# A change to a kernel

A Trainium2 kernel in Tile. Each change is traced through the code before it is run; then its result is given, and at the end why.

## The reference

~~~python
import math
import jax, jax.numpy as jnp
from jax import lax
import numpy as np
D_MODEL = 1024
BATCH = 1
SEQ = 1024
DEPTH = 2
N_MIXERS = 2
EXPAND = 2
E = EXPAND * D_MODEL
A_HEADS = 4
A_DH = E // A_HEADS
A_CONV = 4
QKV_BLOCK = 4
CHUNK = 64
B_CONV = 3
PLE_DIM = 256
N_A = (DEPTH + 1) // 2
N_B = DEPTH // 2
ALPHA = (2.0 * DEPTH) ** 0.25
BETA = (8.0 * DEPTH) ** -0.25
LN_EPS = 1e-5
GN_EPS = 1e-6
kernel_name = "hybrid_mlstm_shortconv_deepnorm"
def _layer_norm(x, g, b):
    xf = x.astype(jnp.float32)
    mu = jnp.mean(xf, axis=-1, keepdims=True)
    var = jnp.mean(jnp.square(xf - mu), axis=-1, keepdims=True)
    y = (xf - mu) * lax.rsqrt(var + LN_EPS) * g.astype(jnp.float32) + b.astype(jnp.float32)
    return y.astype(x.dtype)
def _causal_dwconv(u, w):
    K = w.shape[0]
    return lax.conv_general_dilated(
        u, w[:, None, :].astype(u.dtype), window_strides=(1,), padding=[(K - 1, 0)],
        dimension_numbers=("NWC", "WIO", "NWC"), feature_group_count=u.shape[-1])
def _blockdiag(u, w):
    g, blk, _ = w.shape
    ub = u.reshape(u.shape[:-1] + (g, blk))
    return jnp.einsum("bsgi,gio->bsgo", ub, w.astype(u.dtype)).reshape(u.shape)
def _mlstm_cell(q, k, v, i_pre, f_pre):
    Bsz, S, _ = q.shape
    nc = S // CHUNK
    def heads(t):
        return t.astype(jnp.float32).reshape(Bsz, nc, CHUNK, A_HEADS, A_DH).transpose(1, 0, 3, 2, 4)
    def gates(t):
        return t.astype(jnp.float32).reshape(Bsz, nc, CHUNK, A_HEADS).transpose(1, 0, 3, 2)
    qh = heads(q)
    kh = heads(k) * (A_DH ** -0.5)
    vh = heads(v)
    ig = gates(i_pre)
    lf = jax.nn.log_sigmoid(gates(f_pre))
    causal = jnp.tril(jnp.ones((CHUNK, CHUNK), dtype=bool))
    def body(carry, xs):
        C, n, m = carry
        qc, kc, vc, igc, lfc = xs
        a = jnp.cumsum(lfc, axis=-1)
        Dm = a[..., :, None] - a[..., None, :] + igc[..., None, :]
        Dm = jnp.where(causal, Dm, -jnp.inf)
        g = a + m[..., None]
        mj = jnp.maximum(g, jnp.max(Dm, axis=-1))
        sc = jnp.einsum("bhjd,bhsd->bhjs", qc, kc) * jnp.exp(Dm - mj[..., None])
        inter = jnp.exp(g - mj)
        num = jnp.einsum("bhjs,bhsd->bhjd", sc, vc) \
            + inter[..., None] * jnp.einsum("bhjk,bhvk->bhjv", qc, C)
        den = jnp.sum(sc, axis=-1) + inter * jnp.einsum("bhjk,bhk->bhj", qc, n)
        h = num / jnp.maximum(jnp.abs(den), jnp.exp(-mj))[..., None]
        aL = a[..., -1]
        ws = aL[..., None] - a + igc
        m_new = jnp.maximum(aL + m, jnp.max(ws, axis=-1))
        decay = jnp.exp(ws - m_new[..., None])
        carry_scale = jnp.exp(aL + m - m_new)
        C_new = carry_scale[..., None, None] * C + jnp.einsum("bhsv,bhsk->bhvk", vc * decay[..., None], kc)
        n_new = carry_scale[..., None] * n + jnp.einsum("bhs,bhsk->bhk", decay, kc)
        return (C_new, n_new, m_new), h
    init = (jnp.zeros((Bsz, A_HEADS, A_DH, A_DH), jnp.float32),
            jnp.zeros((Bsz, A_HEADS, A_DH), jnp.float32),
            jnp.zeros((Bsz, A_HEADS), jnp.float32))
    _, hs = lax.scan(body, init, (qh, kh, vh, ig, lf))
    return hs.transpose(1, 0, 3, 2, 4).reshape(Bsz, S, A_HEADS, A_DH)
def _mlstm_branch(x, w_in, conv_w, conv_b, w_q, w_k, w_v, b_i, b_f, gn_w, skip, w_out):
    Bsz, S, _ = x.shape
    proj = x @ w_in.astype(x.dtype)
    xm, o_pre, z, gts = jnp.split(proj, [E, 2 * E, 3 * E], axis=-1)
    i_pre = gts[..., :A_HEADS] + b_i.astype(x.dtype)
    f_pre = gts[..., A_HEADS:] + b_f.astype(x.dtype)
    xc = jax.nn.silu(_causal_dwconv(xm, conv_w) + conv_b.astype(x.dtype))
    q = _blockdiag(xc, w_q)
    k = _blockdiag(xc, w_k)
    v = _blockdiag(xm, w_v)
    h = _mlstm_cell(q, k, v, i_pre, f_pre)
    mu = jnp.mean(h, axis=-1, keepdims=True)
    var = jnp.mean(jnp.square(h - mu), axis=-1, keepdims=True)
    hn = ((h - mu) * lax.rsqrt(var + GN_EPS)).reshape(Bsz, S, E) * gn_w.astype(jnp.float32)
    y = (jax.nn.sigmoid(o_pre.astype(jnp.float32)) * hn
         + skip.astype(jnp.float32) * xc.astype(jnp.float32)) * jax.nn.silu(z.astype(jnp.float32))
    return y.astype(x.dtype) @ w_out.astype(x.dtype)
def _shortconv_branch(x, w_in, conv_w, w_out):
    proj = x @ w_in.astype(x.dtype)
    bg, cg, hx, z = jnp.split(proj, 4, axis=-1)
    u = _causal_dwconv(cg * hx, conv_w)
    y = jax.nn.silu(z) * bg * u
    return y @ w_out.astype(x.dtype)
def setup_inputs(seed: int = 0) -> dict:
    key = jax.random.key(seed)
    ks = jax.random.split(key, 24)
    nrm = jax.random.normal
    f32 = jnp.float32
    return {
        "x": nrm(ks[0], (BATCH, SEQ, D_MODEL), f32),
        "p": nrm(ks[1], (DEPTH, BATCH, SEQ, PLE_DIM), f32),
        "a_w_in": nrm(ks[2], (N_A, D_MODEL, 3 * E + 2 * A_HEADS), f32) * D_MODEL ** -0.5,
        "a_conv_w": nrm(ks[3], (N_A, A_CONV, E), f32) * A_CONV ** -0.5,
        "a_conv_b": 0.01 * nrm(ks[4], (N_A, E), f32),
        "a_w_q": nrm(ks[5], (N_A, E // QKV_BLOCK, QKV_BLOCK, QKV_BLOCK), f32) * QKV_BLOCK ** -0.5,
        "a_w_k": nrm(ks[6], (N_A, E // QKV_BLOCK, QKV_BLOCK, QKV_BLOCK), f32) * QKV_BLOCK ** -0.5,
        "a_w_v": nrm(ks[7], (N_A, E // QKV_BLOCK, QKV_BLOCK, QKV_BLOCK), f32) * QKV_BLOCK ** -0.5,
        "a_b_i": 0.1 * nrm(ks[8], (N_A, A_HEADS), f32),
        "a_b_f": jnp.linspace(3.0, 6.0, A_HEADS, dtype=f32)[None, :] + 0.1 * nrm(ks[9], (N_A, A_HEADS), f32),
        "a_gn_w": 1.0 + 0.02 * nrm(ks[10], (N_A, E), f32),
        "a_skip": 1.0 + 0.02 * nrm(ks[11], (N_A, E), f32),
        "a_w_out": nrm(ks[12], (N_A, E, D_MODEL), f32) * (E ** -0.5) * BETA,
        "b_w_in": nrm(ks[13], (N_B, D_MODEL, 4 * E), f32) * D_MODEL ** -0.5,
        "b_conv_w": nrm(ks[14], (N_B, B_CONV, E), f32) * B_CONV ** -0.5,
        "b_w_out": nrm(ks[15], (N_B, E, D_MODEL), f32) * (E ** -0.5) * BETA,
        "ln_g": 1.0 + 0.02 * nrm(ks[16], (DEPTH, D_MODEL), f32),
        "ln_b": 0.02 * nrm(ks[17], (DEPTH, D_MODEL), f32),
        "ple_w": nrm(ks[18], (DEPTH, PLE_DIM, D_MODEL), f32) * PLE_DIM ** -0.5,
        "ple_gate_w": nrm(ks[19], (DEPTH, D_MODEL, D_MODEL), f32) * D_MODEL ** -0.5,
    }
def reference(x, p, a_w_in, a_conv_w, a_conv_b, a_w_q, a_w_k, a_w_v, a_b_i, a_b_f, a_gn_w,
              a_skip, a_w_out, b_w_in, b_conv_w, b_w_out, ln_g, ln_b, ple_w, ple_gate_w):
    for i in range(DEPTH):
        j = i // N_MIXERS
        if i % N_MIXERS == 0:
            y = _mlstm_branch(x, a_w_in[j], a_conv_w[j], a_conv_b[j], a_w_q[j], a_w_k[j], a_w_v[j],
                              a_b_i[j], a_b_f[j], a_gn_w[j], a_skip[j], a_w_out[j])
        else:
            y = _shortconv_branch(x, b_w_in[j], b_conv_w[j], b_w_out[j])
        x = _layer_norm(ALPHA * x + y, ln_g[i], ln_b[i])
        gate = jax.nn.sigmoid(x @ ple_gate_w[i].astype(x.dtype))
        x = x + gate * (p[i].astype(x.dtype) @ ple_w[i].astype(x.dtype))
    return x
_drawn_inputs = setup_inputs
def setup_inputs(seed=0):
    import zlib
    import numpy as np
    out = dict(_drawn_inputs(seed))
    spreads = {}
    factors = {'a_conv_b': 8.0, 'a_b_i': 64.0, 'a_gn_w': 47.093, 'a_skip': 43.168}
    for name, (base, spread) in spreads.items():
        noise = np.random.default_rng([zlib.crc32(name.encode()), seed]).standard_normal(out[name].shape)
        drawn = base * np.exp(spread * noise) if base else spread * noise
        out[name] = __import__('jax').numpy.asarray(drawn.astype(out[name].dtype))
    for name, factor in factors.items():
        out[name] = (out[name] * factor).astype(out[name].dtype)
    return out
~~~

## The kernel

This version passes the check below. Parts that the changes do not touch are left out, as marked.

~~~python
import math
from contextlib import ExitStack
import concourse.bass as bass
import concourse.tile as tile
from concourse import mybir
from concourse._compat import with_exitstack
F32 = mybir.dt.float32
F32R = mybir.dt.float32r
AF = mybir.ActivationFunctionType
ALU = mybir.AluOpType
P = 128
HALF = 512
SEQ = 1024
DM = 1024
E = 2048
HEADS = 4
CTH = 4
ALPHA = 4.0 ** 0.25
LN_EPS = 1e-5
GN_EPS = 1e-6
FAR = 1.0e30
SLOTS = 98
WARM = 10
GATE_WAITS = (1, 2, 3)
EARLY = "XXXOXO"
PACE = 2.6
SETTLE = 3
AHEAD = {"load": 4, "split": 2}
LATE = {"load": 4, "split": 2}
@with_exitstack
def trunk(ctx: ExitStack, tc: tile.TileContext, I, out: bass.AP):
    nc = tc.nc
    cp = ctx.enter_context(tc.tile_pool(name="const", bufs=1))
    sl = ctx.enter_context(tc.tile_pool(name="slots", bufs=SLOTS))
    sm = ctx.enter_context(tc.tile_pool(name="small", bufs=4))
    ps = ctx.enter_context(tc.tile_pool(name="psum", bufs=8, space=bass.MemoryType.PSUM))
    dr = ctx.enter_context(tc.tile_pool(name="scratch", bufs=1, space=bass.MemoryType.DRAM))
    count = [0]
    part = ["a"]
    def slot(dt=F32):
        count[0] += 1
        return sl.tile([P, HALF], dt, tag="s", name=f"{part[0]}_{count[0]}")
    def bank(dt=F32):
        count[0] += 1
        return ps.tile([P, HALF], dt, tag="p", name=f"P{part[0]}_{count[0]}")
    def small(shape, tag):
        count[0] += 1
        return sm.tile(shape, F32, tag=tag, name=f"{tag}{count[0]}")
    def const(shape, name):
        return cp.tile(shape, F32, name=name)
    mm = nc.tensor.matmul
    def split(src, hi_on, lo_on):
        hi, lo = slot(F32R), slot(F32R)
        if hi_on == "act":
            nc.scalar.copy(hi, src)
        else:
            nc.vector.tensor_copy(hi, src)
        (nc.vector if lo_on == "dve" else nc.gpsimd).tensor_tensor(
            out=lo, in0=src, in1=hi.bitcast(F32), op=ALU.subtract)
        return hi, lo
    def cols(j, n=P):
        return slice(j * n, (j + 1) * n)
    def three(acc, lhs, rhs, first, last):
        (lh, ll), (rh, rl) = lhs, rhs
        mm(acc, lh, rh, start=first, stop=False)
        mm(acc, lh, rl, start=False, stop=False)
        mm(acc, ll, rh, start=False, stop=last)
    xcdram = dr.tile([16, 2, P, HALF], F32, name="xcdram")
    ydram = dr.tile([16, 2, P, HALF], F32, name="ydram")
    mdram = dr.tile([32, P], F32, name="mdram")
    x2dram = dr.tile([8, 2, P, HALF], F32, name="x2dram")
    stream = []
    WA, WB = I["wa"], I["wb"]
    for h in range(HEADS):
        nx, no = 0, 0
        for what in EARLY + "O" * (CTH - EARLY.count("O")):
            if what == "X":
                stream += [("wx", WA[CTH * h + nx, j]) for j in range(2)]
                nx += 1
            else:
                for n in (1, 2):
                    stream += [("wa", WA[16 * n + CTH * h + no, j]) for j in range(2)]
                no += 1
    for h in range(2):
        for c in range(2):
            for k in range(16):
                if c == 0:
                    stream.append(("ya", ydram[k, h]))
                stream.append(("woa", I["woa"][cols(k), cols(c, HALF)]))
    for h in range(2):
        for c in range(8):
            stream += [("wga", I["wga"][c, j]) for j in range(2)]
    for c in range(16):
        for n in (1, 2, 3, 0):
            stream += [("wb", WB[16 * n + c, j]) for j in range(2)]
    for h in range(2):
        for c in range(2):
            for k in range(16):
                stream.append(("wob", I["wob"][cols(k), cols(c, HALF)]))
    for h in range(2):
        for c in range(8):
            stream += [("wgb", I["wgb"][c, j]) for j in range(2)]
    raws, splits = {}, {}
    pos = {"raw": 0, "split": 0, "take": 0}
    ahead = {"load": 4, "split": 2}
    def fetch_one(i):
        if i not in raws:
            raws[i] = slot()
            nc.sync.dma_start(raws[i], stream[i][1])
    def split_one(i):
        fetch_one(i)
        if i not in splits:
            splits[i] = split(raws[i], "act", "dve")
            raws[i] = None
    def prepare(n):
        while pos["split"] < min(pos["take"] + n, len(stream)):
            split_one(pos["split"])
            pos["split"] += 1
    def fetch(n):
        while pos["raw"] < min(pos["take"] + n, len(stream)):
            fetch_one(pos["raw"])
            pos["raw"] += 1
    def take(kind):
        i = pos["take"]
        assert stream[i][0] == kind, (stream[i][0], kind)
        prepare(1 + ahead["split"])
        pos["take"] += 1
        fetch(ahead["load"])
        got = splits[i]
        splits[i] = None
        return got
    def take2(kind):
        return [take(kind), take(kind)]
    def step(gen, n=1):
        return all([next(gen, "end") != "end" for _ in range(n)])
    def drain(gen):
        for _ in gen:
            pass
    xsplit = [[None] * 2 for _ in range(8)]
    def load_x(k, h):
        raw = slot()
        nc.sync.dma_start(raw, I["xt"][cols(k), cols(h, HALF)])
        xsplit[k][h] = split(raw, "act", "dve")
    part[0] = "start"
    warm = cp.tile([P, HALF], mybir.dt.bfloat16, name="warm")
    nc.vector.memset(warm, 0.0)
    acc = bank()
    for n in range(WARM):
        mm(acc, warm[:, :P], warm, start=(n == 0), stop=(n == WARM - 1))
    split_one(0)
    load_x(0, 0)
    split_one(2)
    for k in (1, 2, 3):
        load_x(k, 0)
    split_one(1)
    load_x(4, 0)
    split_one(3)
    for k in (5, 6, 7):
        load_x(k, 0)
    pos["split"] = 4
    cpack = const([P, sum(n for _, n in PACK)], "cpack")
    gpack = slot()[:, :320]
    where = {}
    for key, n in PACK:
        o = sum(m for _, m in PACK[:len(where)])
        where[key] = cpack[:, o:o + n]
    ident, mask = where["ident"], where["mask"]
    convw = where["convw"].rearrange("p (a b) -> p a b", b=4)
    wv = where["wv"].rearrange("p (a b c) -> p a b c", b=4, c=4)
    bconvw = where["bconvw"].rearrange("p (a b) -> p a b", b=3)
    convb, gnw, skip = (where[k] for k in ("convb", "gnw", "skip"))
    lng, lnb = (where[k].rearrange("p (a b) -> p a b", b=8) for k in ("lng", "lnb"))
# ... lines 173 to 175 left out
    for k in range(8):
        load_x(k, 1)
        if k == 3:
            nc.sync.dma_start(cpack, I["cpack"])
            nc.sync.dma_start(gpack, I["gpack"])
    ones = const([P, P], "ones")
    nc.gpsimd.memset(ones, 1.0)
    mhalf = const([P, 4], "mhalf")
    nc.gpsimd.memset(mhalf, -0.5)
    identr = cp.tile([P, P], F32R, name="identr")
    mean = cp.tile([P, P], F32R, name="mean")
    onesr = cp.tile([P, P], F32R, name="onesr")
    qk = const([P, 4, 4, 4], "qk")
    wghl = cp.tile([P, 8, 16], F32R, name="wghl")
    def prepare_constants():
        nc.vector.tensor_copy(identr, ident)
        nc.vector.tensor_copy(onesr, ones)
        nc.vector.tensor_scalar(out=mean, in0=ones, scalar1=1.0 / DM, scalar2=None, op0=ALU.mult)
        prod = slot()[:, :256].rearrange("p (h a b c) -> p h a b c", h=4, b=4, c=4)
        for hd in range(HEADS):
            nc.vector.tensor_tensor(out=prod[:, hd], in0=wq[:, hd].unsqueeze(2).to_broadcast([P, 4, 4, 4]),
                                    in1=wk[:, hd].unsqueeze(1).to_broadcast([P, 4, 4, 4]), op=ALU.mult)
            nc.vector.tensor_reduce(out=qk[:, hd], in_=prod[:, hd], axis=mybir.AxisListType.X, op=ALU.add)
        nc.vector.tensor_scalar(out=qk, in0=qk, scalar1=512.0 ** -0.5, scalar2=None, op0=ALU.mult)
        nc.vector.tensor_copy(wghl[:, :, 0:8], wgt)
        nc.vector.tensor_tensor(out=wghl[:, :, 8:16], in0=wgt, in1=wghl[:, :, 0:8].bitcast(F32), op=ALU.subtract)
    def in_groups(ws, rhs, h, mid=None):
        accs = [bank() for _ in ws]
        for k in range(8):
            if k == 4 and mid is not None:
                mid()
            for acc, w in zip(accs, ws):
                hi, lo = w[k // 4]
                three(acc, (hi[:, cols(k % 4)], lo[:, cols(k % 4)]), rhs[k][h], k == 0, k == 7)
        return accs
    def in_group(w, rhs, h, mid=None):
        return in_groups([w], rhs, h, mid)[0]
    def transposed(parts):
        got = []
        for n in range(2):
            tp = bank(F32R)
            for j in range(4):
                nc.tensor.transpose(tp[:, cols(j)], parts[j][n], identr)
            got.append(tp.bitcast(F32))
        return got
    G = {}
    def gates():
        grow = [slot()[:16, :], slot()[:16, :]]
        for h in range(2):
            acc = bank()[:16, :]
            for k in range(8):
                for n in range(2):
                    mm(acc, wghl[:, k, :], xsplit[k][h][n], start=(k == 0 and n == 0), stop=(k == 7 and n == 1))
            nc.scalar.activation(grow[h], acc, AF.Identity, bias=where["bif"][:16, 0:1])
        yield
        gp = bank()
        for t in range(8):
            nc.tensor.transpose(gp[:, t * 16:(t + 1) * 16], grow[t // 4][:, cols(t % 4)], ident[:16, :16])
        gpv = gp[:, :128].rearrange("p (t g) -> p t g", g=16)
        gt = const([P, 8, 8], "gt")
        nc.vector.tensor_copy(gt, gpv[:, :, 0:8])
        nc.vector.tensor_tensor(out=gt, in0=gt, in1=gpv[:, :, 8:16], op=ALU.add)
        gi, gf = gt[:, :, 0:4], gt[:, :, 4:8]
        shp = [P, 8, 4]
        nabs, e1, u, lf = (const(shp, n) for n in ("nabs", "e1", "u1", "lf"))
        nc.vector.scalar_tensor_tensor(out=nabs, in0=gf, scalar=-1.0, in1=gf, op0=ALU.mult, op1=ALU.min)
        nc.scalar.activation(e1, nabs, AF.Exp)
        nc.vector.tensor_scalar(out=u, in0=e1, scalar1=1.0, scalar2=None, op0=ALU.add)
        ln = const(shp, "ln")
        nc.scalar.activation(ln, u, AF.Ln)
        du = const(shp, "du")
        nc.vector.scalar_tensor_tensor(out=du, in0=u, scalar=-1.0, in1=e1, op0=ALU.add, op1=ALU.subtract)
        nc.vector.reciprocal(u, u)
        nc.vector.tensor_tensor(out=du, in0=du, in1=u, op=ALU.mult)
        nc.vector.tensor_tensor(out=ln, in0=ln, in1=du, op=ALU.subtract)
        nc.vector.scalar_tensor_tensor(out=lf, in0=gf, scalar=0.0, in1=ln, op0=ALU.min, op1=ALU.subtract)
        yield
        ap_ = bank()
        lf2 = lf.rearrange("p t h -> p (t h)")
        mm(ap_[:, 0:32], triu, lf2, start=True, stop=True)
        mm(ap_[:, 32:64], ones, lf2, start=True, stop=True)
        at = const([P, 2, 8, 4], "at")
        nc.vector.tensor_copy(at.rearrange("p a t h -> p (a t h)"), ap_[:, :64])
        aloc, tot = at[:, 0], at[:, 1]
        b = const(shp, "bs")
        nc.vector.tensor_tensor(out=b, in0=gi, in1=aloc, op=ALU.subtract)
        yield
        bp = bank()
        nc.tensor.transpose(bp[:32, :P], b.rearrange("p t h -> p (t h)"), ident)
        br = slot()[:32, :P]
# ... lines 266 to 268 left out
        yield
        clp = bank()
        mm(clp[:, :32], cm[:, P - 1:P].to_broadcast([32, P]), ident[:32, :32], start=True, stop=True)
        cl = const([P, 8, 4], "cl")
        nc.vector.tensor_copy(cl.rearrange("p t h -> p (t h)"), clp[:, :32])
        mst = const([P, 8, 4], "mst")
        nc.vector.memset(mst[:, 0, :], 0.0)
        for h in range(HEADS):
            nc.vector.tensor_tensor_scan(out=mst[:, 1:8, h], data0=cl[:, 0:7, h], data1=tot[:, 0:7, h],
                                         initial=0.0, op0=ALU.max, op1=ALU.add)
        ws = const(shp, "ws")
        nc.vector.tensor_tensor(out=ws, in0=b, in1=tot, op=ALU.add)
        et = const([P, 8, 8, 4], "et")
        for j in range(1, 8):
            if j >= 2:
                nc.vector.tensor_tensor(out=et[:, j, 0:j - 1, :], in0=et[:, j - 1, 0:j - 1, :],
                                        in1=tot[:, j - 1:j, :].to_broadcast([P, j - 1, 4]), op=ALU.add)
            nc.vector.tensor_copy(et[:, j, j - 1, :], ws[:, j - 1, :])
        yield
# ... lines 288 to 301 left out
        nc.scalar.activation(expnm, mj, AF.Exp, scale=-1.0)
        G.update(b=b, et=et, expnm=expnm)
    def taps(dst, src, before, weights, n):
        for d in range(1, n):
            tap = weights[:, n - 1 - d:n - d]
            nc.vector.scalar_tensor_tensor(out=dst[:, d:], in0=src[:, :HALF - d], scalar=tap,
                                           in1=dst[:, d:], op0=ALU.mult, op1=ALU.add)
            if before is not None:
                nc.vector.scalar_tensor_tensor(out=dst[:, :d], in0=before[:, HALF - d:], scalar=tap,
                                               in1=dst[:, :d], op0=ALU.mult, op1=ALU.add)
    for hd in range(HEADS):
# ... lines 313 to 316 left out
        qt = [[None] * 4 for _ in range(2)]
        def mix(dst, c, src, w):
            for o in range(4):
                if c == 0:
                    dst[o] = slot()
                    nc.vector.tensor_scalar(out=dst[o], in0=src, scalar1=w[:, c, o:o + 1], scalar2=None, op0=ALU.mult)
                else:
                    nc.vector.scalar_tensor_tensor(out=dst[o], in0=src, scalar=w[:, c, o:o + 1], in1=dst[o],
                                                   op0=ALU.mult, op1=ALU.add)
# ... lines 326 to 354 left out
        def advance():
            gen = work.pop(0)
            cost = next(gen, None)
            if cost is not None:
                work.insert(min(1, len(work)), gen)
            return cost or 0.0
        def tick():
            credit[0] = min(credit[0], 0.0) + PACE
            while work and credit[0] > 0:
                credit[0] -= advance()
        def start_conv(c, h, acc):
            cv = conv(c, h, acc)
            next(cv)
            work.append(cv)
        side = gates() if hd == 0 else iter(())
        place = [0]
        def between():
            if place[0] not in GATE_WAITS:
                step(side)
            place[0] += 1
            tick()
# ... lines 376 to 391 left out
        def queries(h):
            q = []
            for o in range(4):
                q.append(split(qt[h][o], "act", "dve"))
                qt[h][o] = None
                if o % 2:
                    yield 1.2
            state[h] = q, maxima(h), slot()
        def maxima(h):
            m = slot()
            src = mdram.rearrange("(t h) p -> h t p", h=HEADS)[hd, 4 * h:4 * h + 4, :]
            nc.sync.dma_start(m.rearrange("p (t c) -> p t c", c=P), src.unsqueeze(0).to_broadcast([P, 4, P]))
            return m
# ... lines 405 to 417 left out
        def scores(h, s, q):
            lo = P * max(s - 4 * h, 0)
            acc = bank()
            for c in range(CTH):
                xh, xl = xc[c][s // 4]
                three(acc[:, lo:], (xh[:, cols(s % 4)], xl[:, cols(s % 4)]),
                      (q[c][0][:, lo:], q[c][1][:, lo:]), c == 0, c == CTH - 1)
            return acc
        def weigh(h, s, sc, d, pacc):
            lo = P * max(s - 4 * h, 0)
            nc.vector.tensor_tensor(out=d[:, lo:], in0=sc[:, lo:], in1=d[:, lo:], op=ALU.mult)
            ph, pl = slot(F32R), slot(F32R)
            nc.scalar.copy(ph[:, lo:], d[:, lo:])
            nc.vector.tensor_tensor(out=pl[:, lo:], in0=d[:, lo:], in1=ph[:, lo:].bitcast(F32), op=ALU.subtract)
            if s == 0:
                nc.gpsimd.tensor_copy(pacc, d)
            else:
                nc.gpsimd.tensor_tensor(out=pacc[:, lo:], in0=pacc[:, lo:], in1=d[:, lo:], op=ALU.add)
            return ph, pl
        hnt = [[None] * 4 for _ in range(2)]
        def close(num, j, mv):
            x = slot()
            nc.scalar.copy(x, num[j])
            num[j] = x
            st = small([P, 6], "st")
            nc.vector.bn_stats(st, x)
            nc.vector.bn_aggr(mv[:, j, :], st)
# ... lines 445 to 481 left out
        def lead():
            h, s = items[len(pend)]
            q, m, pacc = state[h]
            d = decay(h, s, m)
            sc = scores(h, s, q)
            pend.append(weigh(h, s, sc, d, pacc))
        def project_gates(c, mid):
            wo = take2("wa")
            wz = take2("wa")
            for h in range(2):
# ... lines 492 to 499 left out
                mid()
        def apply_gates(c, h, so, sz):
            ct = CTH * hd + c
            x = slot()
            nc.sync.dma_start(x, xcdram[ct, h])
            nc.vector.scalar_tensor_tensor(out=so, in0=hnt[h][c], scalar=gnw[:, ct:ct + 1], in1=so,
                                           op0=ALU.mult, op1=ALU.mult)
            nc.vector.scalar_tensor_tensor(out=so, in0=x, scalar=skip[:, ct:ct + 1], in1=so,
                                           op0=ALU.mult, op1=ALU.add)
            nc.vector.tensor_tensor(out=sz, in0=sz, in1=so, op=ALU.mult)
            nc.sync.dma_start(ydram[ct, h], sz)
# ... lines 511 to 527 left out
        for what in EARLY[nx:]:
            if what == "X":
# ... lines 530 to 536 left out
                if nx == CTH:
                    work += [finish_values(0), queries(0), queries(1)]
            else:
                part[0] = "oz"
                if no == EARLY.count("O") - 1:
                    ahead.update(load=0, split=0)
                project_gates(no, between)
                no += 1
        while work:
            advance()
        drain(side)
        part[0] = "at"
        work += [finish_values(1)]
# ... lines 550 to 552 left out
        num = None
        side = iter(())
        for i, (h, s) in enumerate(items):
            if i >= 3:
                tick()
            while i == 7 and work:
                advance()
            if len(pend) < len(items):
                lead()
            if s == 0:
                num = [bank() for _ in range(4)]
                mv = small([P, 4, 2], "mv")
            ph, pl = pend[i]
            pend[i] = None
            for j in range(max(s - 4 * h, 0), 4):
                three(num[j], (ph[:, cols(j)], pl[:, cols(j)]), v[s], s == 0, s == 4 * h + j)
            if s >= 4 * h:
                close(num, s - 4 * h, mv)
            if i >= 4:
                step(side)
            if i == 7:
                ahead.update(LATE)
                fetch(3)
            if i >= 9:
                prepare(i - 8)
            if s == 4 * h + 3:
                drain(side)
                side = norm(h, num, state[h][2], mv)
        part[0] = "oz"
        if hd == HEADS - 1:
            ahead.update(load=16, split=3)
        def settle():
            if not step(side) and held:
                apply_gates(*held.pop(0))
        for c in range(no, CTH):
            project_gates(c, settle)
        drain(side)
        for item in held:
            apply_gates(*item)
    def summed(total, x):
        if not total:
            total.append(x)
        elif len(total) == 1:
            total.append(slot())
            nc.gpsimd.tensor_tensor(out=total[1], in0=total[0], in1=x, op=ALU.add)
        else:
            nc.gpsimd.tensor_tensor(out=total[1], in0=total[1], in1=x, op=ALU.add)
    def project(h, ysp, wkind, residual, r, total):
        ysplit = [None] * 16
        for c in range(2):
            res = []
            acc = [bank() for _ in range(4)]
            for k in range(16):
                if c == 0:
                    ysplit[k] = ysp(k)
                wh, wl = take(wkind)
                if k == 8:
                    for t in range(4):
                        x = slot()
                        nc.sync.dma_start(x, residual(4 * c + t, h))
                        res.append(x)
                for t in range(4):
                    three(acc[t], (wh[:, cols(t)], wl[:, cols(t)]), ysplit[k], k == 0, k == 15)
                if c == 1:
                    ysplit[k] = None
                yield
            for t in range(4):
                nc.vector.scalar_tensor_tensor(out=res[t], in0=res[t], scalar=ALPHA, in1=acc[t],
                                               op0=ALU.mult, op1=ALU.add)
                r.append(res[t])
                summed(total, res[t])
    def summed_rows(stationary, x):
        parts = split(x, "act", "dve")
        yield
        acc = bank()
        for n in range(2):
            mm(acc, stationary, parts[n], start=(n == 0), stop=(n == 1))
        return acc
    def layer_norm(layer, h, r, total, x, xs):
        mu = yield from summed_rows(mean, total[1])
        squares = []
        for k in range(8):
            nc.vector.tensor_tensor(out=r[k], in0=r[k], in1=mu, op=ALU.subtract)
            sq = slot()
            nc.scalar.activation(sq, r[k], AF.Square)
# ... lines 638 to 640 left out
        for _ in range(3):
            yield
        var = bank()
        for j in range(4):
            mm(var[:, cols(j, 4)], squares[1][:, cols(j)], ones[:, :4], start=True, stop=True)
        rt = small([P, 4], "rt")
        nc.vector.tensor_scalar(out=rt, in0=var[:, :16].rearrange("p (j c) -> p j c", c=4)[:, :, 0],
                                scalar1=1.0 / DM, scalar2=LN_EPS, op0=ALU.mult, op1=ALU.add)
        nc.gpsimd.tensor_tensor(out=rt, in0=rt, in1=mhalf, op=ALU.pow)
        diag = slot()
# ... lines 651 to 653 left out
        for _ in range(2):
            yield
        rs = yield from summed_rows(onesr, diag)
        yield
        for k in range(8):
            nc.vector.tensor_tensor(out=r[k], in0=r[k], in1=rs, op=ALU.mult)
            nc.scalar.activation(r[k], r[k], AF.Identity, bias=lnb[:, layer, k:k + 1], scale=lng[:, layer, k:k + 1])
            x[k][h] = r[k]
            xs[k][h] = split(r[k], "act", "dve")
            r[k] = None
            yield
    def ple_operands(layer, pw, pt, deeper):
        todo = [(pw, I["plew"][layer, cols(k), cols(c, HALF)]) for k in range(2) for c in range(2)]
        todo += [(pt[0], I["pt"][layer, cols(k), cols(0, HALF)]) for k in range(2)]
        for n, (dst, src) in enumerate(todo):
            raw = slot()
            nc.sync.dma_start(raw, src)
            yield
            dst.append(split(raw, "act", "dve"))
            ahead["split"] += deeper
            ahead["load"] += deeper
    def second_pt(layer, pt):
        for k in range(2):
            raw = slot()
            nc.sync.dma_start(raw, I["pt"][layer, cols(k), cols(1, HALF)])
            yield
            pt[1].append(split(raw, "act", "dve"))
            yield
    def grid(n, m):
        return [[None] * m for _ in range(n)]
    def both_halves(layer, ysp, wkind, residual, late, early):
        x, xs = grid(8, 2), grid(8, 2)
        rs, totals = [[], []], [[], []]
        for n, _ in enumerate(project(0, ysp(0), wkind, residual, rs[0], totals[0])):
            if n == 29:
                early()
        side = layer_norm(layer, 0, rs[0], totals[0], x, xs)
        for n, _ in enumerate(project(1, ysp(1), wkind, residual, rs[1], totals[1])):
            if n % 2:
                step(side)
            if n >= 20:
                step(late)
        drain(side)
        drain(late)
        return x, xs, layer_norm(layer, 1, rs[1], totals[1], x, xs)
    def gated(layer, wkind, x, xs, pw, pt, side, emit):
        more = second_pt(layer, pt)
        for h in range(2):
            for c in range(8):
                w = take2(wkind)
                acc = in_group(w, xs, h, lambda: step(side))
                step(side)
                step(more)
                pp = bank()
                for k in range(2):
                    wh, wl = pw[2 * k + c // 4]
                    three(pp, (wh[:, cols(c % 4)], wl[:, cols(c % 4)]), pt[h][k], k == 0, k == 1)
                step(side)
                sg = slot()
                nc.scalar.activation(sg, acc, AF.Sigmoid)
                nc.vector.tensor_tensor(out=sg, in0=pp, in1=sg, op=ALU.mult)
                nc.vector.tensor_tensor(out=sg, in0=sg, in1=x[c][h], op=ALU.add)
                emit(c, h, sg)
            drain(side)
    part[0] = "outa"
    ahead.update(load=16, split=4)
    pw, pt = [], ([], [])
    x1, x1s, side = both_halves(0, lambda h: lambda k: take("ya"), "woa",
                                lambda k, h: I["xt"][cols(k), cols(h, HALF)],
                                ple_operands(0, pw, pt, 0), lambda: None)
    ahead.update(load=4, split=2)
    part[0] = "ga"
    x2s = grid(8, 2)
    def keep(c, h, x2):
        nc.sync.dma_start(x2dram[c, h], x2)
        x2s[c][h] = split(x2, "act", "dve")
    gated(0, "wga", x1, x1s, pw, pt, side, keep)
    part[0] = "b"
    yb = grid(16, 2)
    for c in range(16):
        w = take2("wb")
        cg = []
        for h in range(2):
            acc = in_group(w, x2s, h)
            g = slot()
            nc.scalar.copy(g, acc)
            cg.append(g)
        w = take2("wb")
        cv = []
        for h in range(2):
            acc = in_group(w, x2s, h)
            nc.vector.tensor_tensor(out=cg[h], in0=acc, in1=cg[h], op=ALU.mult)
            u = slot()
            nc.vector.tensor_scalar(out=u, in0=cg[h], scalar1=bconvw[:, c, 2:3], scalar2=None, op0=ALU.mult)
            taps(u, cg[h], cg[0] if h else None, bconvw[:, c, :], 3)
            cv.append(u)
        w = take2("wb")
        for h in range(2):
            acc = in_group(w, x2s, h)
            sz = slot()
            nc.scalar.activation(sz, acc, AF.Sigmoid)
            nc.vector.tensor_tensor(out=sz, in0=acc, in1=sz, op=ALU.mult)
            nc.vector.tensor_tensor(out=cv[h], in0=cv[h], in1=sz, op=ALU.mult)
        w = take2("wb")
        for h in range(2):
            acc = in_group(w, x2s, h)
            nc.vector.tensor_tensor(out=cv[h], in0=acc, in1=cv[h], op=ALU.mult)
            yb[c][h] = cv[h]
    part[0] = "outb"
    ybs = []
    def split_yb(n):
        while len(ybs) < min(n, 32):
            h, k = divmod(len(ybs), 16)
            ybs.append(split(yb[k][h], "act", "dve"))
            yb[k][h] = None
    def take_yb(h):
        def get(k):
            i = 16 * h + k
            split_yb(i + 1 if k == 15 else i + 2)
            got = ybs[i]
            ybs[i] = None
            return got
        return get
    ahead.update(load=6, split=3)
    pw, pt = [], ([], [])
    x3, x3s, side = both_halves(1, take_yb, "wob", lambda k, h: x2dram[k, h],
                                ple_operands(1, pw, pt, 1), lambda: split_yb(18))
    part[0] = "gb"
    gated(1, "wgb", x3, x3s, pw, pt, side,
          lambda c, h, x: nc.sync.dma_start(out[cols(c), cols(h, HALF)], x))
PACK = [("ident", 128), ("mask", 128), ("convw", 64), ("convb", 16), ("gnw", 16), ("skip", 16),
        ("wv", 64), ("bconvw", 48), ("lng", 16), ("lnb", 16), ("bif", 1)]
def _layout(inputs):
    import numpy as np
    a = {k: np.asarray(v) for k, v in inputs.items()}
    c = np.ascontiguousarray
    def stationary(w):
        k, n = w.shape
        t = w.reshape(2, 4, P, n // P, P)
        return c(t.transpose(3, 0, 2, 1, 4).reshape(n // P, 2, P, HALF))
    def per_channel(v):
        return c(v.reshape(v.shape[0] // P, P).T)
    win = a["a_w_in"][0]
    f = np.float32
    idx = np.arange(P)
    def flat(v):
        return v.reshape(P, -1)
    def channels_first(v, n):
        return flat(v.reshape(n, 16, P).transpose(2, 1, 0))
    def mixes(v):
        return flat(v.reshape(HEADS, P, 4, 4).transpose(1, 0, 2, 3))
    order = np.arange(E).reshape(HEADS, P, CTH).transpose(0, 2, 1).reshape(-1)
    bif = np.zeros((P, 1), f)
    bif[0:4, 0] = a["a_b_i"][0]
    bif[4:8, 0] = a["a_b_f"][0]
    small = {
        "ident": np.eye(P, dtype=f),
        "mask": np.where(idx[:, None] <= idx[None, :], f(0), f(FAR)).astype(f),
        "convw": channels_first(a["a_conv_w"][0][:, order], 4),
        "convb": per_channel(a["a_conv_b"][0][order]),
        "gnw": per_channel(a["a_gn_w"][0][order]),
        "skip": per_channel(a["a_skip"][0][order]),
        "wv": mixes(a["a_w_v"][0]),
        "bconvw": channels_first(a["b_conv_w"][0], 3),
        "lng": per_channel(a["ln_g"].reshape(-1)),
        "lnb": per_channel(a["ln_b"].reshape(-1)),
        "bif": bif,
    }
    triu = (idx[:, None] <= idx[None, :]).astype(f)
    wgt = flat(win[:, 3 * E:].reshape(8, P, 8).transpose(1, 0, 2))
    return {
        "xt": c(a["x"][0].T),
        "pt": c(a["p"][:, 0].transpose(0, 2, 1)),
        "wa": stationary(win[:, :3 * E].reshape(DM, 3, E)[:, :, order].reshape(DM, 3 * E)),
        "cpack": c(np.concatenate([small[k] for k, _ in PACK], axis=1)),
        "gpack": c(np.concatenate([triu, mixes(a["a_w_k"][0]), mixes(a["a_w_q"][0]), wgt], axis=1)),
        "woa": c(a["a_w_out"][0][order]),
        "wga": stationary(a["ple_gate_w"][0]),
        "wb": stationary(a["b_w_in"][0]),
        "wob": c(a["b_w_out"][0]),
        "wgb": stationary(a["ple_gate_w"][1]),
        "plew": c(a["ple_w"]),
    }
def build(arrays):
    import concourse.bacc as bacc
    nc = bacc.Bacc("TRN2", target_bir_lowering=False, num_devices=1)
    I = {k: nc.dram_tensor(k, v.shape, mybir.dt.from_np(v.dtype), kind="ExternalInput").ap()
         for k, v in arrays.items()}
    out = nc.dram_tensor("out", (DM, SEQ), F32, kind="ExternalOutput").ap()
    with tile.TileContext(nc) as tc:
        trunk(tc, I, out)
    return nc
def kernel(**inputs):
    from concourse.bass_utils import run_bass_kernel_spmd
    arrays = _layout(inputs)
    nc = build(arrays)
    r = run_bass_kernel_spmd(nc, [arrays], core_ids=[0])
    return r.results[0]["out"].T.reshape(1, SEQ, DM)
~~~

## The check

Each version is built for the chip and then run in the instruction-level simulator with its race detector on. The run must end, and the outputs must be finite and agree with the reference within bounds. A version can fail by a data race, a semaphore race, a deadlock, NaN or inf, wrong values, a read of memory that it has not written, or a refusal by the build. The simulator fills memory that was never written with NaN and refuses most reads of bytes that still belong to an earlier tile. Tile gives a tile its slot at its first write; tiles of one tag take their slots in the order in which the code first writes them, while other ready work may be reordered; a deadlock over slots is found when the kernel is built.

## Change 1, to the kernel above

~~~diff
--- before.py
+++ after.py
@@ -27,6 +27,7 @@
 SETTLE = 3
 AHEAD = {"load": 4, "split": 2}
 LATE = {"load": 4, "split": 2}
+ORDER = (0, 4, 1, 5, 2, 6, 3, 7)
 @with_exitstack
 def trunk(ctx: ExitStack, tc: tile.TileContext, I, out: bass.AP):
     nc = tc.nc
@@ -60,13 +61,14 @@
         return hi, lo
     def cols(j, n=P):
         return slice(j * n, (j + 1) * n)
-    def three(acc, lhs, rhs, first, last):
+    def three(acc, lhs, rhs, first, last, onto=False):
         (lh, ll), (rh, rl) = lhs, rhs
-        mm(acc, lh, rh, start=first, stop=False)
-        mm(acc, lh, rl, start=False, stop=False)
-        mm(acc, ll, rh, start=False, stop=last)
+        mm(acc, lh, rh, start=first, stop=False, skip_group_check=onto)
+        mm(acc, lh, rl, start=False, stop=False, skip_group_check=onto)
+        mm(acc, ll, rh, start=False, stop=last, skip_group_check=onto)
     xcdram = dr.tile([16, 2, P, HALF], F32, name="xcdram")
     ydram = dr.tile([16, 2, P, HALF], F32, name="ydram")
+    ybdram = dr.tile([16, 2, P, HALF], F32, name="ybdram")
     mdram = dr.tile([32, P], F32, name="mdram")
     x2dram = dr.tile([8, 2, P, HALF], F32, name="x2dram")
     stream = []
@@ -88,19 +90,19 @@
                     stream.append(("ya", ydram[k, h]))
                 stream.append(("woa", I["woa"][cols(k), cols(c, HALF)]))
     for h in range(2):
-        for c in range(8):
+        for c in (range(8) if h == 0 else ORDER):
             stream += [("wga", I["wga"][c, j]) for j in range(2)]
-    for c in range(16):
-        for n in (1, 2, 3, 0):
-            stream += [("wb", WB[16 * n + c, j]) for j in range(2)]
     for h in range(2):
         for c in range(2):
             for k in range(16):
+                if c == 0:
+                    stream.append(("yb", ybdram[k, h]))
                 stream.append(("wob", I["wob"][cols(k), cols(c, HALF)]))
     for h in range(2):
-        for c in range(8):
+        for c in (range(8) if h == 0 else ORDER):
             stream += [("wgb", I["wgb"][c, j]) for j in range(2)]
     raws, splits = {}, {}
+    fence = [[what for what, _ in stream].index("yb")]
     pos = {"raw": 0, "split": 0, "take": 0}
     ahead = {"load": 4, "split": 2}
     def fetch_one(i):
@@ -113,11 +115,11 @@
             splits[i] = split(raws[i], "act", "dve")
             raws[i] = None
     def prepare(n):
-        while pos["split"] < min(pos["take"] + n, len(stream)):
+        while pos["split"] < min(pos["take"] + n, fence[0]):
             split_one(pos["split"])
             pos["split"] += 1
     def fetch(n):
-        while pos["raw"] < min(pos["take"] + n, len(stream)):
+        while pos["raw"] < min(pos["take"] + n, fence[0]):
             fetch_one(pos["raw"])
             pos["raw"] += 1
     def take(kind):
@@ -699,7 +701,7 @@
     def gated(layer, wkind, x, xs, pw, pt, side, emit):
         more = second_pt(layer, pt)
         for h in range(2):
-            for c in range(8):
+            for c in (range(8) if h == 0 else ORDER):
                 w = take2(wkind)
                 acc = in_group(w, xs, h, lambda: step(side))
                 step(side)
@@ -723,61 +725,176 @@
                                 ple_operands(0, pw, pt, 0), lambda: None)
     ahead.update(load=4, split=2)
     part[0] = "ga"
-    x2s = grid(8, 2)
+    ops = {key: [None] * 4 for key in ("n11", "b21", "t2", "t1", "n3", "n22", "n4")}
+    raw2 = grid(8, 2)
+    def split_negative(src):
+        hi, lo = slot(F32R), slot(F32R)
+        nc.scalar.activation(hi, src, AF.Copy, scale=-1.0)
+        nc.vector.scalar_tensor_tensor(out=lo, in0=src, scalar=-1.0, in1=hi.bitcast(F32),
+                                       op0=ALU.mult, op1=ALU.subtract)
+        return hi, lo
+    def difference(a, b):
+        d = slot()
+        nc.vector.tensor_tensor(out=d, in0=a, in1=b, op=ALU.subtract)
+        return d
     def keep(c, h, x2):
         nc.sync.dma_start(x2dram[c, h], x2)
-        x2s[c][h] = split(x2, "act", "dve")
+        k = c % 4
+        raw2[c][h] = x2
+        if h == 0:
+            if c < 4:
+                ops["n11"][k] = split_negative(x2)
+            else:
+                ops["b21"][k] = split(x2, "act", "dve")
+        elif c < 4:
+            t1 = difference(x2, raw2[k][0])
+            ops["t1"][k] = split(t1, "act", "dve")
+        else:
+            n3 = difference(raw2[k][1], x2)
+            t2 = difference(raw2[k][0], n3)
+            ops["t2"][k] = split(t2, "act", "dve")
+            n4 = difference(raw2[k + 4][0], t2)
+            ops["n3"][k] = split(n3, "act", "dve")
+            ops["n4"][k] = split(n4, "act", "dve")
+            ops["n22"][k] = split_negative(x2)
+            for c, h in ((k, 0), (k, 1), (k + 4, 0), (k + 4, 1)):
+                raw2[c][h] = None
     gated(0, "wga", x1, x1s, pw, pt, side, keep)
     part[0] = "b"
-    yb = grid(16, 2)
+    PRODUCTS = ("a11", "a12", "s2", "s1", "s3", "s4", "a22")
+    MOVING = {"a11": "n11", "a12": "b21", "s2": "t2", "s1": "t1", "s3": "n3", "s4": "n22", "a22": "n4"}
+    groups = []
     for c in range(16):
-        w = take2("wb")
-        cg = []
-        for h in range(2):
-            acc = in_group(w, x2s, h)
-            g = slot()
-            nc.scalar.copy(g, acc)
-            cg.append(g)
-        w = take2("wb")
-        cv = []
-        for h in range(2):
-            acc = in_group(w, x2s, h)
-            nc.vector.tensor_tensor(out=cg[h], in0=acc, in1=cg[h], op=ALU.mult)
-            u = slot()
-            nc.vector.tensor_scalar(out=u, in0=cg[h], scalar1=bconvw[:, c, 2:3], scalar2=None, op0=ALU.mult)
-            taps(u, cg[h], cg[0] if h else None, bconvw[:, c, :], 3)
-            cv.append(u)
-        w = take2("wb")
-        for h in range(2):
-            acc = in_group(w, x2s, h)
-            sz = slot()
-            nc.scalar.activation(sz, acc, AF.Sigmoid)
-            nc.vector.tensor_tensor(out=sz, in0=acc, in1=sz, op=ALU.mult)
-            nc.vector.tensor_tensor(out=cv[h], in0=cv[h], in1=sz, op=ALU.mult)
-        w = take2("wb")
-        for h in range(2):
-            acc = in_group(w, x2s, h)
-            nc.vector.tensor_tensor(out=cv[h], in0=acc, in1=cv[h], op=ALU.mult)
-            yb[c][h] = cv[h]
+        groups += [(16 + c, 32 + c), (48 + c, c)]
+    raw_w, left = {}, {}
+    def fetch_raw(g):
+        if g < len(groups) and g not in raw_w:
+            raw_w[g] = {}
+            for i, j in ((0, 0), (0, 1), (1, 0), (1, 1)):
+                t = slot()
+                nc.sync.dma_start(t, WB[groups[g][i], j])
+                raw_w[g][f"a{i + 1}{j + 1}"] = t
+    def total(a, b):
+        d = slot()
+        nc.vector.tensor_tensor(out=d, in0=a, in1=b, op=ALU.add)
+        return d
+    def prepare_left(g, n):
+        if g >= len(groups):
+            return
+        if n == 0:
+            fetch_raw(g)
+            fetch_raw(g + 1)
+        w, what = raw_w[g], PRODUCTS[n]
+        if what == "s2":
+            w["s1"] = total(w["a21"], w["a22"])
+            w["s2"] = total(w["s1"], w["a11"])
+        elif what == "s1":
+            w["s3"] = total(w["a11"], w["a21"])
+            w["s4"] = total(w["s2"], w["a12"])
+            w["a11"] = w["a21"] = w["a12"] = w["s2"] = None
+        left[g, n] = split(w[what], "act", "dve")
+        if what not in ("a11", "a12", "s2"):
+            w[what] = None
+    order = []
+    for g in range(0, 2):
+        order += [(g, 0), (g, 1)]
+    for g in range(0, 2):
+        order += [(g, n) for n in range(2, 7)]
+    for g in range(2, len(groups)):
+        order += [(g, n) for n in range(7)]
+    LEAD = 3
+    prepared = [0]
+    def prepare_products(n):
+        while prepared[0] < min(n, len(order)):
+            prepare_left(*order[prepared[0]])
+            prepared[0] += 1
+    class Group:
+        pass
+    live = {}
+    convolved = {}
+    def evacuated(src, scale=1.0):
+        t = slot()
+        nc.scalar.activation(t, src, AF.Copy, scale=scale)
+        return t
+    def emit_y(c, h, y):
+        nc.sync.dma_start(ybdram[c, h], y)
+    def silu(z):
+        sg = slot()
+        nc.scalar.activation(sg, z, AF.Sigmoid)
+        nc.vector.tensor_tensor(out=sg, in0=z, in1=sg, op=ALU.mult)
+        return sg
+    def gate_product(a, b):
+        nc.vector.tensor_tensor(out=a, in0=a, in1=b, op=ALU.mult)
+    def convolve(c, h, src, before):
+        u = slot()
+        nc.vector.tensor_scalar(out=u, in0=src, scalar1=bconvw[:, c, 2:3], scalar2=None, op0=ALU.mult)
+        taps(u, src, before, bconvw[:, c, :], 3)
+        return u
+    def product(g, n):
+        what = PRODUCTS[n]
+        if n == 0:
+            live[g] = Group()
+        s = live[g]
+        c, gates_of = divmod(g, 2)
+        if n in (0, 1, 3):
+            acc = bank()
+            setattr(s, ("b1", "b3", None, "b2")[n], acc)
+        else:
+            acc = s.b1 if what in ("s2", "s3", "a22") else s.b2
+        wh, wl = left.pop((g, n))
+        xs = ops[MOVING[what]]
+        for k in range(4):
+            three(acc, (wh[:, cols(k)], wl[:, cols(k)]), xs[k], n in (0, 1, 3) and k == 0, k == 3,
+                  n not in (0, 1, 3))
+        if what == "a11":
+            s.m1 = evacuated(acc, -1.0)
+        elif what == "a12":
+            s.c11 = s.m1
+            nc.vector.tensor_tensor(out=s.c11, in0=acc, in1=s.m1, op=ALU.add)
+            if gates_of:
+                s.c11 = silu(s.c11)
+                if g > 1:
+                    gate_product(s.c11, convolved[c][0])
+        elif what == "s2":
+            s.u2 = evacuated(acc)
+        elif what == "s1":
+            s.m5 = evacuated(acc)
+        elif what == "s3":
+            s.c22 = s.m5
+            nc.vector.tensor_tensor(out=s.c22, in0=acc, in1=s.m5, op=ALU.add)
+        elif what == "s4":
+            s.c12 = s.u2
+            nc.vector.scalar_tensor_tensor(out=s.c12, in0=acc, scalar=-1.0, in1=s.u2,
+                                           op0=ALU.mult, op1=ALU.subtract)
+            if gates_of:
+                y = silu(s.c12)
+                gate_product(y, s.c22)
+                gate_product(y, convolved[c][1])
+                emit_y(c, 1, y)
+            else:
+                gate_product(s.c22, s.c12)
+        else:
+            if gates_of:
+                if g == 1:
+                    gate_product(s.c11, convolved[c][0])
+                nc.vector.tensor_tensor(out=s.c11, in0=acc, in1=s.c11, op=ALU.mult)
+                emit_y(c, 0, s.c11)
+                del convolved[c]
+            else:
+                nc.vector.tensor_tensor(out=s.c11, in0=acc, in1=s.c11, op=ALU.mult)
+                convolved[c] = [convolve(c, 0, s.c11, None), convolve(c, 1, s.c22, s.c11)]
+            del live[g]
+    for i, (g, n) in enumerate(order):
+        prepare_products(i + 1 + LEAD)
+        product(g, n)
     part[0] = "outb"
-    ybs = []
-    def split_yb(n):
-        while len(ybs) < min(n, 32):
-            h, k = divmod(len(ybs), 16)
-            ybs.append(split(yb[k][h], "act", "dve"))
-            yb[k][h] = None
-    def take_yb(h):
-        def get(k):
-            i = 16 * h + k
-            split_yb(i + 1 if k == 15 else i + 2)
-            got = ybs[i]
-            ybs[i] = None
-            return got
-        return get
-    ahead.update(load=6, split=3)
+    ops.clear()
+    fence[0] = len(stream)
+    ahead.update(load=16, split=4)
     pw, pt = [], ([], [])
-    x3, x3s, side = both_halves(1, take_yb, "wob", lambda k, h: x2dram[k, h],
-                                ple_operands(1, pw, pt, 1), lambda: split_yb(18))
+    x3, x3s, side = both_halves(1, lambda h: lambda k: take("yb"), "wob", lambda k, h: x2dram[k, h],
+                                ple_operands(1, pw, pt, 0), lambda: None)
+    ahead.update(load=4, split=2)
     part[0] = "gb"
     gated(1, "wgb", x3, x3s, pw, pt, side,
           lambda c, h, x: nc.sync.dma_start(out[cols(c), cols(h, HALF)], x))
~~~

### Trace

1. Hunks in order.
- `ORDER = (0, 4, 1, 5, 2, 6, 3, 7)`: a new constant.
- `three` gains `onto`, passed as `skip_group_check`; new DRAM tile `ybdram` [16, 2, 128, 512].
- Stream: `wga` and `wgb` follow `ORDER` for h=1; `wb` entries go; `yb` loads from `ybdram` come in; `fence` is the first `yb` index.
- `prepare` and `fetch` stop at `fence[0]`.
- `gated` walks c in `ORDER` for h=1.
- `keep` builds seven moving operands in `ops`; phase "b" becomes seven products per pair of weight tiles, in banks `b1`, `b2`, `b3` (tag "p") and slots (tag "s"); results go to `ybdram`; "outb" takes `yb` from the stream.

2. Do stream and takes agree? Both use `range(8) if h == 0 else ORDER`. `w`, `pw[2 * k + c // 4]`, `cols(c % 4)`, `x[c][h]` and `emit(c, h, sg)` are all indexed by c. `drain(side)` after h=0 fills `x[.][1]`. The last `wga` entry is `fence[0] - 1`, inside `min(...)`, so it is split.

3. Moving operands. Write B_jh for K half j, token half h. At h=0: `n11` = -B11, `b21` = B21. At h=1, c=0: `t1` = B12-B11 = T1. At c=4, `raw2[0][1]` was set one trip earlier. Then `n3` = B12-B22 = -T3, `t2` = B11-B12+B22 = T2, `n4` = B21-T2 = -T4, `n22` = -B22. The last pair, 3 then 7, fills k=3, so all seven lists are complete. `split_negative` forms lo = (-src) - hi.

4. Are the all-plus sums on the weight side right? `WB[tile, j]` holds K half j, four k blocks by `cols(k)`. Put A11' = -A11, A12' = -A12. Then `s2` = A21+A22+A11 = S1-A11' = S2'; `s3` = A11+A21 = -S3'; `s4` = s2+A12 = -S4'. In `product`:
- n=0: `b1` = A11·n11 = M1'; `m1` = -b1 = A11B11.
- n=1: `b3` = A12B21; `c11` = C11.
- n=2: `b1` += S2'T2, giving U2'; copied to `u2`.
- n=3: `b2` = S1T1 = M5; copied to `m5`.
- n=4: `b1` += s3·n3 = M7', giving U3'; `c22` = U3'+M5. The A11 terms: -B11+T2+n3 = 0. A21: T2+n3+T1 = B12. A22: T2+T1 = B22. This is C22.
- n=5: `b2` += s4·n22; `c12` = -b2-u2. A11: B22+B11-T2 = B12. A12: B22. A21 and A22: -T1+B22-T2 = 0. This is C12.
- n=6: `b1` += A22·n4. A11: 0. A21: T2+n3 = B11. A22: T2+n4 = B21. This is C21.

5. Gates. An even g is (16+c, 32+c) = (cg, hx): `c22 *= c12` is half 1, `c11 *= acc` is half 0, and `convolve(c, 1, s.c22, s.c11)` takes the already multiplied half 0 as `before`. An odd g is (48+c, c) = (z, bg): half 1 is silu(C12)·C22·conv, half 0 is silu(C11)·conv·C21. Is `convolved[0]` there in time? `order` starts (0,0),(0,1),(1,0),(1,1),(0,2..6),(1,2..6). At (1,1) `if g > 1` skips the product; `if g == 1` applies it at (1,6), after (0,6). For g=3 to 31, (g-1,6) comes first.

6. `prepare_left`. `a11` and `a12` survive n=0,1; n=2 makes `s1`, `s2`; n=3 reads `a11`, `a21`, `s2`, `a12` before setting them to None, then splits `s1`; `a22` lasts to n=6. `fetch_raw(32)` is stopped by `g < len(groups)`. `prepare_products(i + 4)` puts `left[g, n]` in place before the pop.

7. Accumulating after a read. `start` is true only for n in (0,1,3) at k=0, each on a fresh `bank()`, and that matmul writes all 128×512. The Trainium skill, PSUM — Partial Sum Buffer, states that `last_mm` leaves the written-bits set, that ScalarE and VectorE do not change them, and that a synchronised read of a partial sum is allowed. Its warning is a second `first_mm` in the same bank; `b1`, `b2`, `b3` are separate full-bank tiles, and `b1` stays live until n=6. The read by `evacuated(acc)` and the next matmul touch the same tile, so Tile tracks the write-after-read. Live banks: two `b1` plus `b2` or `b3`, against 8.

8. Operands. Each new VectorE instruction has at most one PSUM input (`in0=acc`, `in1` in SBUF), which is the limit that page gives. No new GpSimd instruction or DMA touches PSUM. All tiles start at partition 0. `split_negative` writes F32R from ScalarE and VectorE and reads `hi.bitcast(F32)`; both are 4-byte SBUF tiles and the scale is an immediate. On `skip_group_check` the Trainium skill does not say; it is set exactly on the `start=False` groups that follow a stop.

9. Slots in "ga", 98 available. At h=0, c=7 before the matmuls: weights 4+4+2 raw = 10, `xs` 32, `x` 1+8, `pw` 8, `pt` 8, `raw2` 7, `ops` 14: 88 at most. The layer_norm lines with further temporaries are left out. At h=1, in `keep` for c=6: `ops` 16+20+2+8 = 46, differences 3, `xs` 16, `x` 2, `raw2` 6, `pw` 8, `pt[1]` 4, weights 4+2: 91. At c=7 the sixteen `xs` are last read before `keep` allocates. Every slot counted as free has readers traced earlier.

10. Slots in "b". `ops` holds 7×4×2 = 56. Trip 0: 12 raw and 8 `left` give 76; `m1` makes 77; the pop leaves 75. Trip 1: +4 = 79, then 77. Trip 2: +4 = 81, five freed. Middle trip: 56, raw up to 8, sums up to 4, `left` 8, and `c11`, `u2`, `m5`, silu, two convolved and two pending stores, 8: 84. The last group fetches nothing. There is room on every trip.

11. `ybdram`. `emit_y(c, 1, y)` at n=5 and `emit_y(c, 0, s.c11)` at n=6 of each odd g write all 32 pieces. Could the look-ahead trace a load first? `min(pos["take"] + n, fence[0])` blocks it until `fence[0] = len(stream)`, which follows the product loop. Queue order alone would not order these DMAs; `ybdram` is a pool tile, so Tile puts a completion wait between store and load. `x2dram[c, h]` is still stored for every c and h.

12. "outb". `ysp(k)` takes `yb` then `wob` at c=0, matching the stream. With load 16 and split 4: about 12 raw, 10 split, `ysplit` 32, `res` 8, and at h=1 `x`, `xs` 24 at most as `r` converts, while `ops` is released. `pw` arrives from n=20, as `ysplit` frees. The removed `split_yb` carried no explicit waits. The new name `total` is shadowed by parameters in `summed`, `project` and `layer_norm`.

13. Accuracy. Sums are formed in fp32 before each hi/lo split and have up to four terms, so rounding grows by a small factor over the three-product scheme.

14. Weighing. The algebra closes for all four quadrants, no read precedes its write, and slot counts peak at 91 of 98. What remains possible: a slot deadlock from the thin margin in "ga", then a refusal of the reopened groups. The riskiest new access is the accumulation onto `s.b1` after `evacuated(acc)`, closed by `n in (0, 1, 3) and k == 0` with a fresh `bank()`. The version is expected to pass.

Verdict before the run: it passes the check (chance of passing: 80 in 100).

### Result

The version passed the check. It also gave the right result on a Trainium2 chip.

## Why change 1 passed

A near version produced NaN or inf:

~~~text
NonfiniteError: ybdram_71 has 65536 nan elements, 100%
~~~

From that version to this one:

~~~diff
--- before.py
+++ after.py
@@ -62,9 +62,9 @@
     def cols(j, n=P):
         return slice(j * n, (j + 1) * n)
-    def three(acc, lhs, rhs, first, last):
+    def three(acc, lhs, rhs, first, last, onto=False):
         (lh, ll), (rh, rl) = lhs, rhs
-        mm(acc, lh, rh, start=first, stop=False)
-        mm(acc, lh, rl, start=False, stop=False)
-        mm(acc, ll, rh, start=False, stop=last)
+        mm(acc, lh, rh, start=first, stop=False, skip_group_check=onto)
+        mm(acc, lh, rl, start=False, stop=False, skip_group_check=onto)
+        mm(acc, ll, rh, start=False, stop=last, skip_group_check=onto)
     xcdram = dr.tile([16, 2, P, HALF], F32, name="xcdram")
     ydram = dr.tile([16, 2, P, HALF], F32, name="ydram")
@@ -103,4 +103,5 @@
             stream += [("wgb", I["wgb"][c, j]) for j in range(2)]
     raws, splits = {}, {}
+    fence = [[what for what, _ in stream].index("yb")]
     pos = {"raw": 0, "split": 0, "take": 0}
     ahead = {"load": 4, "split": 2}
@@ -115,9 +116,9 @@
             raws[i] = None
     def prepare(n):
-        while pos["split"] < min(pos["take"] + n, len(stream)):
+        while pos["split"] < min(pos["take"] + n, fence[0]):
             split_one(pos["split"])
             pos["split"] += 1
     def fetch(n):
-        while pos["raw"] < min(pos["take"] + n, len(stream)):
+        while pos["raw"] < min(pos["take"] + n, fence[0]):
             fetch_one(pos["raw"])
             pos["raw"] += 1
@@ -844,5 +845,6 @@
         xs = ops[MOVING[what]]
         for k in range(4):
-            three(acc, (wh[:, cols(k)], wl[:, cols(k)]), xs[k], n in (0, 1, 3) and k == 0, k == 3)
+            three(acc, (wh[:, cols(k)], wl[:, cols(k)]), xs[k], n in (0, 1, 3) and k == 0, k == 3,
+                  n not in (0, 1, 3))
         if what == "a11":
             s.m1 = evacuated(acc, -1.0)
@@ -888,4 +890,5 @@
     part[0] = "outb"
     ops.clear()
+    fence[0] = len(stream)
     ahead.update(load=16, split=4)
     pw, pt = [], ([], [])
~~~

The riskiest place is the round trip through `ybdram`. The `yb` loads sit in `stream` directly after the last `wga` entry, but the stores, `emit_y(c, 1, y)` and `emit_y(c, 0, s.c11)`, are traced only in the product loop that follows `gated(0, "wga", ...)`.

The rule comes from the code and from Tile's tracking: a load waits only for stores traced before it. With `len(stream)` as the bound and `ahead.update(load=4, split=2)`, the last `take("wga")` calls look past the `wga` entries and trace `dma_start(raws[i], ybdram[0, 0])` before any store exists. The message fits: 65536 elements is 128 × 512, one whole piece, 100% NaN, which is the simulator's fill for unwritten memory. It names no piece; `ybdram[0, 0]` is likely, being first in the stream.

Here `min(pos["take"] + n, fence[0])` in `prepare` and `fetch` stops the look-ahead at the first `yb`, and `fence[0] = len(stream)` lifts the bound after all 32 stores are traced. The Trainium skill, DMA: Bandwidth & Descriptors, says a dependent DMA must wait on the writer's completion semaphore; Tile supplies that wait once the store comes first.

On a chip the unfenced load would likely carry stale DRAM into the `wob` projection (not run).

The trace in hindsight. The forecast was right. Step 11 decided it: it asked whether the look-ahead could trace a `yb` load first and closed on `fence[0]`, the line the near version lacks. Step 14 ranked the accumulation onto `s.b1` as riskiest and not the `ybdram` load. The result settles the slot margin of step 9, which rested partly on left-out layer_norm lines, the acceptance of `skip_group_check` left open in step 8, and the accuracy estimate of step 13. The chip run supports step 7 on accumulating after a read.

To carry over. When a change puts loads from a DRAM scratch tile into a prefetch stream, run the look-ahead by hand at the last takes before those entries and check that a bound keeps each load from being traced before its store.
